# Staging the normalised activations of the later norms in PSUM banks instead of the SBUF buffer HF

A Trainium2 kernel in raw Bass, reviewed for correctness before it was run.

## The reference

~~~python
import math
import jax, jax.numpy as jnp
from jax import lax
import numpy as np
D_MODEL = 1024
BATCH = 1
SEQ = 1024
DEPTH = 2
SSD_HEADS = 8
SSD_HEAD_DIM = 64
SSD_GROUPS = 2
SSD_STATE = 128
SSD_CONV = 5
SSD_CHUNK = 128
SSD_INNER = SSD_HEADS * SSD_HEAD_DIM
SSD_XBC = SSD_INNER + 2 * SSD_GROUPS * SSD_STATE
GMLP_GROUPS = 4
GMLP_GROUP_DIM = 64
GMLP_WIDTH = GMLP_GROUPS * GMLP_GROUP_DIM
GMLP_CHUNK = 128
ATTN_HEADS = 4
ATTN_HEAD_DIM = 64
ATTN_WIDTH = ATTN_HEADS * ATTN_HEAD_DIM
ATTN_WINDOWS = (128, 512, 2048)
ATTN_DILATIONS = (1, 4, 16)
REL_BUCKETS = 32
REL_MAX_DISTANCE = 1024
MIX_WIDTH = SSD_INNER + GMLP_WIDTH + ATTN_WIDTH
IN_WIDTHS = (SSD_XBC, SSD_INNER, 2 * SSD_HEADS, GMLP_WIDTH, GMLP_WIDTH, ATTN_WIDTH, ATTN_WIDTH, ATTN_WIDTH)
IN_WIDTH = SSD_XBC + SSD_INNER + 2 * SSD_HEADS + 2 * GMLP_WIDTH + 3 * ATTN_WIDTH
FFN_DIM = 2816
FFN_CONV = 3
NORM_EPS = 1e-6
NEG_INF = -1e30
kernel_name = 'hybrid_ssd_gmlp_dilated_attn_encoder'
def rmsnorm(x, g):
    xf = x.astype(jnp.float32)
    y = xf * lax.rsqrt(jnp.mean(xf * xf, axis=-1, keepdims=True) + NORM_EPS)
    return (y * g.astype(jnp.float32)).astype(x.dtype)
def dwconv_centred(x, w, b):
    k, c = w.shape
    y = lax.conv_general_dilated(x, w[:, None, :].astype(x.dtype), window_strides=(1,),
                                 padding=[(k // 2, k // 2)],
                                 dimension_numbers=('NWC', 'WIO', 'NWC'),
                                 feature_group_count=c)
    return y + b
def ssd_chunked(x, dt, a_neg, bm, cm):
    b, s, g, hg, p = x.shape
    n = bm.shape[-1]
    q = SSD_CHUNK
    nc = s // q
    xdt = (x.astype(jnp.float32) * dt[..., None]).reshape(b, nc, q, g, hg, p)
    acs = jnp.cumsum((dt * a_neg).reshape(b, nc, q, g, hg), axis=2)
    bc = bm.astype(jnp.float32).reshape(b, nc, q, g, n)
    cc = cm.astype(jnp.float32).reshape(b, nc, q, g, n)
    tri = jnp.tril(jnp.ones((q, q), dtype=bool))
    seg = acs[:, :, :, None] - acs[:, :, None, :]
    decay_in = jnp.exp(jnp.where(tri[:, :, None, None], seg, NEG_INF))
    cb = jnp.einsum('bctgn,bcsgn->bctsg', cc, bc)
    y_diag = jnp.einsum('bctsg,bctsgh,bcsghp->bctghp', cb, decay_in, xdt)
    decay_out = jnp.exp(acs[:, :, -1:] - acs)
    states = jnp.einsum('bcsgn,bcsgh,bcsghp->bcghpn', bc, decay_out, xdt)
    chunk_decay = jnp.exp(acs[:, :, -1])
    def step(h, inp):
        st, dec = inp
        return h * dec[..., None, None] + st, h
    h0 = jnp.zeros((b, g, hg, p, n), jnp.float32)
    _, prev = lax.scan(step, h0, (jnp.moveaxis(states, 1, 0), jnp.moveaxis(chunk_decay, 1, 0)))
    prev = jnp.moveaxis(prev, 0, 1)
    y_off = jnp.einsum('bctgn,bcghpn,bctgh->bctghp', cc, prev, jnp.exp(acs))
    return (y_diag + y_off).reshape(b, s, g, hg, p)
def ssd_mixer(xbc, z, dt_raw, conv_w, conv_b, dt_bias, a_log, d_skip, out_gain):
    b, s, _ = xbc.shape
    hg = SSD_HEADS // SSD_GROUPS
    xbc_c = jax.nn.silu(dwconv_centred(xbc, conv_w, conv_b))
    xs, bm, cm = jnp.split(xbc_c, [SSD_INNER, SSD_INNER + SSD_GROUPS * SSD_STATE], axis=-1)
    xs = xs.reshape(b, s, SSD_GROUPS, hg, SSD_HEAD_DIM)
    bm = bm.reshape(b, s, SSD_GROUPS, SSD_STATE)
    cm = cm.reshape(b, s, SSD_GROUPS, SSD_STATE)
    dt = jax.nn.softplus(dt_raw.astype(jnp.float32).reshape(b, s, 2, SSD_HEADS)
                         + dt_bias.astype(jnp.float32)).reshape(b, s, 2, SSD_GROUPS, hg)
    a_neg = -jnp.exp(a_log.astype(jnp.float32)).reshape(2, SSD_GROUPS, hg)
    flip = lambda t: jnp.flip(t, axis=1)
    y_fwd = ssd_chunked(xs, dt[:, :, 0], a_neg[0], bm, cm)
    y_bwd = flip(ssd_chunked(flip(xs), flip(dt[:, :, 1]), a_neg[1], flip(bm), flip(cm)))
    y = y_fwd + y_bwd + d_skip.astype(jnp.float32).reshape(SSD_GROUPS, hg)[..., None] * xs
    y = y.reshape(b, s, SSD_INNER) * jax.nn.silu(z.astype(jnp.float32))
    y = rmsnorm(y.reshape(b, s, SSD_GROUPS, SSD_INNER // SSD_GROUPS),
                out_gain.reshape(SSD_GROUPS, SSD_INNER // SSD_GROUPS))
    return y.reshape(b, s, SSD_INNER).astype(xbc.dtype)
def gmlp_mixer(u, v, v_gain, w_s, b_s):
    b, s, _ = u.shape
    nc = s // GMLP_CHUNK
    u = jax.nn.gelu(u)
    v = rmsnorm(jax.nn.gelu(v), v_gain)
    vc = v.reshape(b, nc, GMLP_CHUNK, GMLP_GROUPS, GMLP_GROUP_DIM)
    mixed = jnp.einsum('gts,bcsge->bctge', w_s, vc) + jnp.swapaxes(b_s, 0, 1)[:, :, None]
    return u * mixed.reshape(b, s, GMLP_WIDTH)
def rel_bucket(rel):
    nb = REL_BUCKETS // 2
    max_exact = nb // 2
    n = jnp.abs(rel)
    large = max_exact + (jnp.log(jnp.maximum(n, 1).astype(jnp.float32) / max_exact)
                         / math.log(REL_MAX_DISTANCE / max_exact) * (nb - max_exact)).astype(jnp.int32)
    large = jnp.minimum(large, nb - 1)
    return jnp.where(rel > 0, nb, 0) + jnp.where(n < max_exact, n, large)
def dilated_branch(q, k, v, window, dil, rel_table):
    b, s, h, e = q.shape
    half = window // (2 * dil)
    length = s // dil
    nb = -(-length // half)
    lp = nb * half
    def residues(t):
        return t.reshape(b, length, dil, h, e).transpose(0, 2, 1, 3, 4)
    def key_blocks(t):
        tp = jnp.pad(residues(t), ((0, 0), (0, 0), (half, lp - length + half), (0, 0), (0, 0)))
        tp = tp.reshape(b, dil, nb + 2, half, h, e)
        return jnp.concatenate([tp[:, :, i:i + nb] for i in range(3)], axis=3)
    qb = jnp.pad(residues(q), ((0, 0), (0, 0), (0, lp - length), (0, 0), (0, 0))).reshape(b, dil, nb, half, h, e)
    kb = key_blocks(k)
    vb = key_blocks(v)
    rel = jnp.arange(3 * half)[None, :] - half - jnp.arange(half)[:, None]
    bias = jnp.transpose(rel_table[rel_bucket(rel * dil)], (2, 0, 1)).astype(jnp.float32)
    key_pos = jnp.arange(nb)[:, None] * half - half + jnp.arange(3 * half)[None, :]
    mask = (jnp.abs(rel) <= half)[None] & ((key_pos >= 0) & (key_pos < length))[:, None, :]
    logits = jnp.einsum('brcthe,brcshe->brchts', qb, kb).astype(jnp.float32) * (e ** -0.5) + bias
    logits = jnp.where(mask[:, None], logits, NEG_INF)
    lse = jax.nn.logsumexp(logits, axis=-1)
    probs = jnp.exp(logits - lse[..., None]).astype(v.dtype)
    out = jnp.einsum('brchts,brcshe->brcthe', probs, vb).reshape(b, dil, lp, h, e)[:, :, :length]
    out = out.transpose(0, 2, 1, 3, 4).reshape(b, s, h, e)
    lse = lse.transpose(0, 1, 2, 4, 3).reshape(b, dil, lp, h)[:, :, :length]
    lse = lse.transpose(0, 2, 1, 3).reshape(b, s, h)
    return out, lse
def attn_mixer(q, k, v, q_gain, k_gain, rel_table):
    b, s, _ = q.shape
    q = rmsnorm(q.reshape(b, s, ATTN_HEADS, ATTN_HEAD_DIM), q_gain)
    k = rmsnorm(k.reshape(b, s, ATTN_HEADS, ATTN_HEAD_DIM), k_gain)
    v = v.reshape(b, s, ATTN_HEADS, ATTN_HEAD_DIM)
    outs, lses = [], []
    for window, dil in zip(ATTN_WINDOWS, ATTN_DILATIONS):
        o, l = dilated_branch(q, k, v, window, dil, rel_table)
        outs.append(o)
        lses.append(l)
    weights = jax.nn.softmax(jnp.stack(lses), axis=0)
    out = jnp.sum(weights[..., None] * jnp.stack(outs).astype(jnp.float32), axis=0)
    return out.reshape(b, s, ATTN_WIDTH).astype(v.dtype)
def conv_ffn(x, w_up, conv_w, conv_b, w_down):
    hid = dwconv_centred(x @ w_up, conv_w, conv_b)
    gate, val = jnp.split(hid, 2, axis=-1)
    return (jax.nn.silu(gate) * val) @ w_down
def setup_inputs(seed: int = 0) -> dict:
    key = jax.random.key(seed)
    ks = jax.random.split(key, 24)
    nrm = lambda k, shape, scale: jax.random.normal(k, shape, jnp.float32) * scale
    dt0 = jnp.exp(jax.random.uniform(ks[5], (DEPTH, 2, SSD_HEADS), jnp.float32,
                                     math.log(1e-3), math.log(1e-1)))
    return {
        'x': nrm(ks[0], (BATCH, SEQ, D_MODEL), 1.0),
        'mix_norm_gain': 1.0 + nrm(ks[1], (DEPTH, D_MODEL), 0.02),
        'w_in': nrm(ks[2], (DEPTH, D_MODEL, IN_WIDTH), D_MODEL ** -0.5),
        'ssd_conv_w': nrm(ks[3], (DEPTH, SSD_CONV, SSD_XBC), SSD_CONV ** -0.5),
        'ssd_conv_b': nrm(ks[4], (DEPTH, SSD_XBC), 0.02),
        'ssd_dt_bias': dt0 + jnp.log(-jnp.expm1(-dt0)),
        'ssd_a_log': jnp.log(jax.random.uniform(ks[6], (DEPTH, 2, SSD_HEADS), jnp.float32, 1.0, 16.0)),
        'ssd_d': 1.0 + nrm(ks[7], (DEPTH, SSD_HEADS), 0.02),
        'ssd_out_gain': 1.0 + nrm(ks[8], (DEPTH, SSD_INNER), 0.02),
        'gmlp_v_gain': 1.0 + nrm(ks[9], (DEPTH, GMLP_WIDTH), 0.02),
        'gmlp_w_s': nrm(ks[10], (DEPTH, GMLP_GROUPS, GMLP_CHUNK, GMLP_CHUNK), GMLP_CHUNK ** -0.5),
        'gmlp_b_s': 1.0 + nrm(ks[11], (DEPTH, GMLP_GROUPS, GMLP_CHUNK), 0.02),
        'attn_q_gain': 1.0 + nrm(ks[12], (DEPTH, ATTN_HEAD_DIM), 0.02),
        'attn_k_gain': 1.0 + nrm(ks[13], (DEPTH, ATTN_HEAD_DIM), 0.02),
        'rel_bias_table': nrm(ks[14], (REL_BUCKETS, ATTN_HEADS), 0.2),
        'w_out': nrm(ks[15], (DEPTH, MIX_WIDTH, D_MODEL), MIX_WIDTH ** -0.5),
        'ffn_norm_gain': 1.0 + nrm(ks[16], (DEPTH, D_MODEL), 0.02),
        'ffn_w_up': nrm(ks[17], (DEPTH, D_MODEL, 2 * FFN_DIM), D_MODEL ** -0.5),
        'ffn_conv_w': nrm(ks[18], (DEPTH, FFN_CONV, 2 * FFN_DIM), FFN_CONV ** -0.5),
        'ffn_conv_b': nrm(ks[19], (DEPTH, 2 * FFN_DIM), 0.02),
        'ffn_w_down': nrm(ks[20], (DEPTH, FFN_DIM, D_MODEL), FFN_DIM ** -0.5),
    }
def reference(x, mix_norm_gain, w_in, ssd_conv_w, ssd_conv_b, ssd_dt_bias, ssd_a_log, ssd_d,
              ssd_out_gain, gmlp_v_gain, gmlp_w_s, gmlp_b_s, attn_q_gain, attn_k_gain,
              rel_bias_table, w_out, ffn_norm_gain, ffn_w_up, ffn_conv_w, ffn_conv_b, ffn_w_down):
    split_points = np.cumsum(IN_WIDTHS)[:-1].tolist()
    for l in range(DEPTH):
        h = rmsnorm(x, mix_norm_gain[l])
        proj = h @ w_in[l]
        xbc, z, dt_raw, gu, gv, q, k, v = jnp.split(proj, split_points, axis=-1)
        y_ssd = ssd_mixer(xbc, z, dt_raw, ssd_conv_w[l], ssd_conv_b[l], ssd_dt_bias[l],
                          ssd_a_log[l], ssd_d[l], ssd_out_gain[l])
        y_gmlp = gmlp_mixer(gu, gv, gmlp_v_gain[l], gmlp_w_s[l], gmlp_b_s[l])
        y_attn = attn_mixer(q, k, v, attn_q_gain[l], attn_k_gain[l], rel_bias_table)
        y = jnp.concatenate([y_ssd, y_gmlp.astype(x.dtype), y_attn], axis=-1)
        x = x + y @ w_out[l]
        x = x + conv_ffn(rmsnorm(x, ffn_norm_gain[l]), ffn_w_up[l], ffn_conv_w[l],
                         ffn_conv_b[l], ffn_w_down[l])
    return x
_drawn_inputs = setup_inputs
def setup_inputs(seed=0):
    import zlib
    import numpy as np
    out = dict(_drawn_inputs(seed))
    spreads = {}
    factors = {'ssd_d': 7.777,
     'ssd_out_gain': 3.649,
     'gmlp_v_gain': 7.428,
     'gmlp_b_s': 7.479,
     'attn_q_gain': 8.0,
     'attn_k_gain': 8.0,
     'rel_bias_table': 4.821,
     'ffn_norm_gain': 3.344,
     'ffn_conv_b': 3.377}
    for name, (base, spread) in spreads.items():
        noise = np.random.default_rng([zlib.crc32(name.encode()), seed]).standard_normal(out[name].shape)
        drawn = base * np.exp(spread * noise) if base else spread * noise
        out[name] = __import__('jax').numpy.asarray(drawn.astype(out[name].dtype))
    for name, factor in factors.items():
        out[name] = (out[name] * factor).astype(out[name].dtype)
    return out
~~~

## The kernel before

This version passed the check below.

Parts that the change does not touch are left out, as marked.

~~~python
import concourse.bass as bass
from concourse import mybir
from contextlib import ExitStack
import numpy as np
F32 = mybir.dt.float32
F32R = mybir.dt.float32r
ALU = mybir.AluOpType
ACT = mybir.ActivationFunctionType
AX = mybir.AxisListType
P = 128
DEPTH, SEQ, DM = 2, 1024, 1024
KT = DM // P
NT = SEQ // P
HALF = 512
HEADS, HD, GROUPS, STATE = 8, 64, 2, 128
INNER = HEADS * HD
XBC_T = (INNER + 2 * GROUPS * STATE) // P
CONV = 5
GG, GW = 4, 256
AH_, AD, AW = 4, 64, 256
FFN = 2816
FT = FFN // P
UC = 256
NG = FFN // UC
XBC_U = XBC_T * P // UC
QKV_U, TOK_U = 3, 4
IN_U = QKV_U + XBC_U + TOK_U
OUT_U = DM // UC
UNITS = IN_U + OUT_U + 3 * NG
SLOTS = 2
DTW = 16
W_PITCH = (UC + DTW, UC)
W_AT = (0, KT * (UC + DTW))
EPS = 1e-6
NBUCK = 32
STEPS = NT * AH_
LINKS = NT - 1
G_FIRST = 2 * KT
G_HEAVY = (6, 11, 16, 21, 25, 30)
G_STEP = [10, 12, 10, 10] + [9 if j in G_HEAVY else 7 if j < G_HEAVY[0] else 6 for j in range(4, STEPS)]
G_LAST = 10
G_AT = [G_FIRST + sum(G_STEP[:j]) for j in range(STEPS + 1)]
assert G_AT[STEPS] + G_LAST == STEPS * KT
def gates_done(first, end):
    return range(first // KT, end // KT)
A_XBC = QKV_U * NT
A_TOK = A_XBC + 2 * XBC_T
A_UP = A_TOK + TOK_U * NT
A_FILLS = A_UP + 8 * NG
A_BANK = ([0, 1, 2, 5, 3, 4, 6, 0] + [(1, 2, 0)[i % 3] for i in range(2 * NT)]
          + [i % 2 for i in range(2 * XBC_T + TOK_U * NT)])
B_FILLS = 4 * OUT_U + 16 * NG
BF = 2 * KT
W_ORDER = [(dt, th) for part in range(2) for th in range(2) for dt in range(part * 4, part * 4 + 4)]
T_ORDER = [(dt, th) for th in range(2) for dt in range(KT)]
def norm_order(n):
    return W_ORDER if n % 2 else T_ORDER
def norm_sums(n):
    seen, out = set(), []
    for i, (_, th) in enumerate(norm_order(n)):
        if th in seen:
            out.append(i)
        seen.add(th)
    return out
def norm_done(n, th):
    return 1 + max(j for j, i in enumerate(norm_sums(n)) if norm_order(n)[i][1] == th)
XT_BANK = (3, 4, 6, 7)
def bank_used(f):
    return max([0] + [g + 1 for g in range(f) if A_BANK[g] == A_BANK[f]])
SUMS = 2 * (KT - 1)
NB = (3, 7)
_PARTS = [("mix_gain", KT), ("ffn_gain", KT), ("conv_w", XBC_T * CONV), ("conv_b", XBC_T),
          ("dt_bias", 16), ("a_log", 16), ("d_skip", HEADS), ("out_gain", INNER), ("v_gain", GW),
          ("b_s", GG), ("q_gain", 1), ("k_gain", 1), ("w_s", GG * P), ("w_dt", KT * 16),
          ("ffn_conv", 2 * FT * 4)]
PAR = {}
_at = 0
for _n, _w in _PARTS:
    PAR[_n] = (_at, _w)
    _at += _w
NPAR = _at
class Steps:
    def __init__(self, eng, sem, per_pass):
        self.eng, self.sem, self.per = eng, sem, per_pass
    def begin(self, n):
        self.base, self.k = n * self.per, 0
    def then(self, ins):
        ins.then_inc(self.sem, 1)
        self.k += 1
        self.eng.wait_ge(self.sem, self.base + self.k)
    def end(self):
        assert self.k == self.per, f"{self.sem}: {self.k} steps, not {self.per}"
def trunk(nc, xT, xtok, wst, params, consts, onehot, lnrow, table, outT):
    xspill = nc.dram_tensor("xspill", (P, KT, SEQ), F32, kind="Internal").ap()
    xbc_d = nc.dram_tensor("xbc_d", (NT, P, XBC_T, P), F32, kind="Internal").ap()
    tok_d = nc.dram_tensor("tok_d", (TOK_U - 1, P, NT, UC), F32, kind="Internal").ap()
    row_d = nc.dram_tensor("row_d", (AH_, 2 * SEQ), F32, kind="Internal").ap()
    toe_d = nc.dram_tensor("toe_d", (AH_, P * (2 * SEQ + 1)), F32, kind="Internal").ap()
    toe_rows = toe_d.rearrange("h (p n) -> p h n", p=P)[:, :, 0:2 * SEQ]
    toe_cols = toe_d[:, 0:P * 2 * SEQ].rearrange("h (p n) -> p h n", p=P)
    with ExitStack() as ctx:
        top = [-(-nc.sbuf_base // 32) * 32]
        def place(name, shape, at=None, dt=F32):
            size = 4 * int(np.prod(shape[1:]))
            if at is None:
                at = top[0]
                top[0] += -(-size // 32) * 32
            return nc.alloc_sbuf_tensor_at(name, shape, dt, offset=at)
        RAW = place("RAW", [P, 2, 1024])
        WH = place("WH", [P, W_AT[1] + 2048], dt=F32R)
        WL = place("WL", [P, W_AT[1] + 2048], dt=F32R)
        PARM = place("PARM", [P, NPAR])
        CST = place("CST", [P, 4 * P + 20])
        QSL = place("QSL", [P, AH_, P], top[0], F32R)
        U = place("U", [P, NT, 16])
        LDT = place("LDT", [P, NT, 16])
        DT = place("DT", [P, NT, 16])
        ACS = place("ACS", [P, NT, 16])
        VS = place("VS", [P, P], top[0])
        DEC = place("DEC", [P, NT, 16])
        GSQ = place("GSQ", [P, UC], top[0])
        SPL = place("SPL", [P, NT, 16])
        DTA = place("DTA", [P, NT, 16])
        EACS = place("EACS", [P, NT, 16])
        CDEC = place("CDEC", [P, NT, 16])
        WST = place("WST", [P, NT, 16])
        EA = place("EA", [P, 16])
        VSS = place("VSS", [P, NT])
        VR = place("VR", [P, NT])
        MN = place("MN", [P, AH_], top[0])
        RSUM = place("RSUM", [P, 2, AH_], top[0] + 32)
        YSS = place("YSS", [P, NT, 2])
        RC = place("RC", [P, AH_], top[0])
        YR = place("YR", [P, NT, 2])
        MS = place("MS", [P, 2, 4], top[0])
        IR = place("IR", [P, 2, 4], top[0] + 32)
        FOLD = place("FOLD", [P, AD], top[0])
        QSS = place("QSS", [P, 2, NT * AH_])
        TAB = place("TAB", [NBUCK, AH_], top[0])
        NACS = place("NACS", [P, NT, 16])
        QGN = place("QGN", [P, 1])
        ident, tri_f, tri_b, ones = (CST[:, i * P:(i + 1) * P] for i in range(4))
        fourth, fours = CST[:, 4 * P:4 * P + 4], CST[:, 4 * P + 4:4 * P + 20]
        def par_(name, a=0, b=None):
            at, w = PAR[name]
            return PARM[:, at + a:at + (w if b is None else b)]
        h_at = top[0]
        top[0] += 2 * KT * SEQ * 4
        HH = place("HH", [P, KT, SEQ], h_at, F32R)
        HL = place("HL", [P, KT, SEQ], h_at + KT * SEQ * 4, F32R)
        x_at = top[0]
        top[0] += KT * SEQ * 4
        X = place("X", [P, KT, SEQ], x_at)
        KX = place("KX", [P, AH_, SEQ], x_at, F32R)
        QH = place("QH", [P, AH_, SEQ], x_at + 4 * AH_ * SEQ, F32R)
        YT = place("YT", [P, NT, INNER + GW], x_at)
        YA = place("YA", [P, 2, SEQ], x_at + 4 * NT * (INNER + GW))
        u_at = top[0]
        assert u_at + 57376 <= nc.sbuf_top, (u_at + 57376, nc.sbuf_top)
        ACC = place("ACC", [P, SEQ], u_at + 16384)
        SQ = place("SQ", [P, 4, HALF], u_at + 24576)
        HF = place("HF", [P, 4, HALF], u_at + 32768)
        ROW = place("ROW", [AH_, 2 * SEQ], u_at + 40992)
        OH = place("OH", [NBUCK, 2 * SEQ], u_at + 49184)
        XTOK = place("XTOK", [P, NT, DM], u_at)
        SQT = place("SQT", [P, 2, DM], u_at + 32768)
        KN = place("KN", [P, NT, AW], u_at)
        QN = place("QN", [P, NT, AW], u_at + 8192)
        VX = place("VX", [P, NT, AH_, 2 * AD], u_at + 16384, F32R)
        JUNK8 = place("JUNK8", [P, NT, AW], u_at + 32768)
        PAD = place("PAD", [P, 2, SEQ + 4], u_at + 32768)
        CV = place("CV", [P, 2, SEQ], u_at + 40992)
        KL = place("KL", [P, 2, SEQ], u_at + 49184, F32R)
        QL = place("QL", [P, 2, SEQ], u_at + 49184, F32R)
        TOE = place("TOE", [P, 2, SEQ], u_at)
        PTX = place("PTX", [P, 2, NT, P], u_at + 8192, F32R)
        LG = place("LG", [P, 2, SEQ], u_at + 32768)
        ST = place("ST", [P, 2, 4, UC], u_at + 40992)
        SEG1 = place("SEG1", [P, 4, 4, P], u_at)
        YN = place("YN", [P, 2, INNER], u_at + 20480)
        ZG = place("ZG", [P, 2, 3, UC], u_at + 8192)
        JUNK = place("JUNK", [P, GROUPS, 256], u_at + 16384)
        XBS = place("XBS", [P, 2, XBC_T, P], u_at + 49184)
        XBR = place("XBR", [P, 2, XBC_T, P], u_at)
        AHI = [place(f"AHI{i}", [P, 2, SEQ], u_at + i * 40992, F32R) for i in range(2)]
        ALO = [place(f"ALO{i}", [P, 2, SEQ], u_at + 8192 + i * 40992, F32R) for i in range(2)]
        FPAD = place("FPAD", [P, 2, SEQ + 2], u_at + 16384)
        CVG = place("CVG", [P, 2, SEQ], u_at + 24608)
        CVV = place("CVV", [P, 2, SEQ], u_at + 32800)
# ... lines 190 to 195 left out
        BW = work("BW", [P, NT, INNER])
        CURF = work("CURF", [P, INNER])
        XS = work("XS", [P, 2, INNER])
        BC = work("BC", [P, 2, GROUPS, P])
        XW = work("XW", [P, INNER])
        seg_at = m_at[0]
        SEG = [work("SEG0", [P, 4, 4, P]), SEG1]
        XWA = place("XWA", [P, 2, INNER], seg_at)
        BSTA = place("BSTA", [P, 2, GROUPS * STATE], seg_at + 2 * 4 * INNER)
# ... lines 205 to 207 left out
        MHL = place("MHL", [P, 2, 4, P], m_at[0], F32R)
        IDR = place("IDR", [P, P], m_at[0] + 4096, F32R)
        FAR = place("FAR", [P, 2, P], m_at[0] + 4608, F32R)
        SEL = place("SEL", [P, 16], m_at[0] + 5632, F32R)
        GRP = place("GRP", [P, GG], m_at[0] + 5696, F32R)
        BST = place("BST", [P, P], m_at[0] + 5728, F32R)
        assert m_at[0] + 6240 <= x_at, (m_at[0] + 6240 - x_at)
        PS = ctx.enter_context(nc.psum_tensor("PS", [P, 8, HALF], F32))
        def sem(name):
            return ctx.enter_context(nc.semaphore(name))
# ... lines 218 to 227 left out
        inv_ready, rs_ready, nb_ready, ib_ready = sem("inv_ready"), sem("rs_ready"), sem("nb_ready"), sem("ib_ready")
        hf_ready, hh_ready, h_ready = sem("hf_ready"), sem("hh_ready"), sem("h_ready")
        norm_step, settled = sem("norm_step"), sem("settled")
        x_spilled, y_out = sem("x_spilled"), sem("y_out")
# ... lines 232 to 249 left out
        ab_full, curf_ready, y12_done, gt_done = sem("ab_full"), sem("curf_ready"), sem("y12_done"), sem("gt_done")
        far_ready, ldt_ready = sem("far_ready"), sem("ldt_ready")
        exp_ready, w_masked, yo_full, sf_full = sem("exp_ready"), sem("w_masked"), sem("yo_full"), sem("sf_full")
        xw_ready, yd_full, yz_ready, yss_ready = sem("xw_ready"), sem("yd_full"), sem("yz_ready"), sem("yss_ready")
        vn_ready, mx_full, chunk_done, chunk_step = sem("vn_ready"), sem("mx_full"), sem("chunk_done"), sem("chunk_step")
        yinv_ready, yr_ready, yr_step = sem("yinv_ready"), sem("yr_ready"), sem("yr_step")
        qsq_ready, qinv_ready, st_done = sem("qsq_ready"), sem("qinv_ready"), sem("st_done")
        qr_ready, qn_ready, qt_full, qt_ready, q_step = (
            sem("qr_ready"), sem("qn_ready"), sem("qt_full"), sem("qt_ready"), sem("q_step"))
        toe_full = [sem("toe_full0"), sem("toe_full1")]
        qh_ready, kx_in, qx_in = sem("qh_ready"), sem("kx_in"), sem("qx_in")
        y2_ready, bst_zero = sem("y2_ready"), sem("bst_zero")
        vh_ready, qs_ready, vo_ready, fold_done = sem("vh_ready"), sem("qs_ready"), sem("vo_ready"), sem("fold_done")
        s_full, lg_ready, pr_ready = sem("s_full"), sem("lg_ready"), sem("pr_ready")
        pt_full, pta_ready, ptd_ready, av_done = sem("pt_full"), sem("pta_ready"), sem("ptd_ready"), sem("av_done")
        att_done, att_step = sem("att_done"), sem("att_step")
        yn_ready, yt_full, yh_ready, yl_ready = sem("yn_ready"), sem("yt_full"), sem("yh_ready"), sem("yl_ready")
        f_tap, f_conv, f_silu, f_hi, act_ready, f_step = (
            sem("f_tap"), sem("f_conv"), sem("f_silu"), sem("f_hi"), sem("act_ready"), sem("f_step"))
        block = ctx.enter_context(nc.Block())
        def settle(eng):
            eng.sem_inc(settled, 1)
        def bank(b, n=1):
            return PS[:, b, :] if n == 1 else PS[:, b:b + n, :].rearrange("p a b -> p (a b)")
        def half(th):
            return slice(th * HALF, (th + 1) * HALF)
        def own(h):
            return slice(AD * (h % 2), AD * (h % 2) + AD)
        def weight_block(w, s, a, n):
            at = W_AT[s] + a // UC * W_PITCH[s] + a % UC
            return w[:, at:at + n]
        def dt_weights(w):
            return w[:, 0:W_AT[1]].rearrange("p (k n) -> p k n", k=KT)[:, :, UC:UC + DTW]
        def per_head(t, w=HD):
            return t.unsqueeze(2).to_broadcast((P, t.shape[1], w))
        def back(i):
            return XBS[:, i % 4] if i % 4 < 2 else XBR[:, i % 2]
        @block.sync
        def _(sp):
            def weights(l, first, last):
                def unit(u):
                    for hf in range(2):
                        sp.wait_ge(w_ready, (l * UNITS + u) * 2 + hf + 1)
                        sp.dma_start(RAW[:, hf, :], wst[l * UNITS + u, hf]).then_inc(raw_full[hf], 16)
                if last - first == 1:
                    unit(first)
                else:
                    settle(sp)
                    with sp.Fori(first, last) as u:
# ... lines 299 to 372 left out
            for th, k in ((0, slice(0, KT)), (1, slice(0, 4)), (1, slice(4, KT))):
                sp.wait_ge(b_free, BF + 4 + DEPTH * B_FILLS - 16 + KT * th + k.stop)
                sp.dma_start(outT[:, k, half(th)], X[:, k, half(th)]).then_inc(y_out, 16)
            sp.wait_ge(y_out, 48)
        @block.gpsimd
        def _(pool):
            pool.sem_inc(w_ready, 2)
            with pool.Fori(0, DEPTH * UNITS // SLOTS) as r:
                for s in range(SLOTS):
                    for hf in range(2):
# ... lines 383 to 391 left out
                        pool.wait_ge(hi_done, n + 1)
                        nc.gpsimd.tensor_tensor(lo, raw, hi.bitcast(F32), ALU.subtract).then_inc(w_ready, 1)
        @block.tensor
        def _(pe):
            def mm3(out, ws, xs, first, last, before=None):
                (wh, wl), (xh, xl) = ws, xs
                ins = nc.tensor.matmul(out, wh, xh, start=first, stop=False)
                if before is not None:
                    ins.then_inc(before, 1)
                nc.tensor.matmul(out, wh, xl, start=False, stop=False)
# ... lines 402 to 419 left out
            def columns_tile_late(s, ct, th, bank_n, low_ready):
# ... lines 421 to 429 left out
                return last
            def columns_tile(u, s, ct, th, bank_n, begins, at=None, between=None):
                tok = half(th)
                for k in range(KT):
# ... lines 434 to 444 left out
            def first_unit(l, u, s, n0, n):
                unit_ready(l, u)
                pe.wait_ge(a_free, n0 + 4)
                for th in range(2):
                    for k in range(KT):
                        if th == 0 and k == 4:
                            norm_spread(n, 1)
                        if th == 0 and k == 6:
                            norm_back(n, 1)
                        pe.wait_ge(h_ready, (2 * n + th) * KT + k + 1)
                        for ct in range(2):
                            last = mm3(bank(2 * ct + th), wtile(s, k * UC + ct * P),
# ... lines 457 to 479 left out
            def keys_unit(l, a0):
# ... lines 481 to 483 left out
                for th in range(2):
                    for k in range(KT):
                        if th == 0 and k == 2:
                            norm_spread(n, 1)
                        if th == 0 and k == 5:
                            norm_back(n, 1)
                        pe.wait_ge(h_ready, (2 * n + th) * KT + k + 1)
                        for t in range(th * 4, th * 4 + 4):
                            if k == 0:
# ... lines 493 to 496 left out
            def first_keys_unit():
                def turn(i):
# ... lines 499 to 502 left out
                    if i >= 4:
                        pe.wait_ge(h_ready, i - 3)
                    for t in range(4):
                        last = nc.tensor.transpose(PS[:, XT_BANK[i % 4], t * P:(t + 1) * P],
# ... lines 507 to 511 left out
                for th in range(2):
                    for k in range(KT):
                        if th == 0 and k in (0, 4):
                            pe.wait_ge(w_ready, 2 + 1 + k // 4)
                        pe.wait_ge(h_ready, th * KT + k + 1 if th == 0 or k else 2 * KT)
                        for t in range(th * 4, th * 4 + 4):
                            if k == 0:
# ... lines 519 to 533 left out
            for l in range(DEPTH):
# ... lines 535 to 789 left out
                for i, (dt, th) in enumerate(W_ORDER):
# ... lines 791 to 805 left out
                    follows = i in (6, 8, 14)
                    at, between = {12: (4, norm_spread), 13: (4, norm_back)}.get(i, (None, None))
                    columns_tile(u, s, ct, th, 4 + i % 4, follows, at, between and (lambda: between(n, 0))
                                 ).then_inc(b_full, 1)
# ... lines 810 to 814 left out
                def down(g, unit, s, spread=False):
# ... lines 816 to 818 left out
                    for i, (dt, th) in enumerate(T_ORDER):
                        if spread and i == 10:
                            norm_spread(2 * l + 2, 0)
                        if spread and i == 13:
                            norm_back(2 * l + 2, 0)
                        tok = half(th)
                        pe.wait_ge(b_free, BF + n0 + i + 1)
                        for k in range(2):
                            last = mm3(bank(4 + i % 4), wtile(s, k * 1024 + dt * P),
                                       (AHI[g % 2][:, k, tok], ALO[g % 2][:, k, tok]), k == 0, k == 1,
                                       w_used if i == k == 0 else None)
                        last.then_inc(b_full, 1)
                f0 = IN_U + OUT_U
# ... lines 832 to 839 left out
                    up(NG - 1, UNITS - 4 + part, (UNITS + part) % SLOTS, part)
                down(NG - 2, UNITS - 2, UNITS % SLOTS)
                down(NG - 1, UNITS - 1, (UNITS - 1) % SLOTS, l + 1 < DEPTH)
        @block.scalar
        def _(act):
            A = nc.scalar.activation
            def squares(n, b_value, first, end):
                for i in range(first, end):
                    dt, th = norm_order(n)[i]
                    act.wait_ge(b_free, b_value + i + 1)
                    to = ACC[:, half(th)]
                    if i in norm_sums(n):
                        j = norm_sums(n).index(i)
                        if j >= 4:
                            act.wait_ge(sq_used, (n - 1) * SUMS + j - 3)
                        to = SQ[:, j % 4, :]
                    A(to, X[:, dt, half(th)], ACT.Square).then_inc(sq_ready, 1)
            def root(n, th):
                act.wait_ge(inv_ready, 2 * (n - 1) + th + 1)
                A(IR[:, th], MS[:, th], ACT.Sqrt).then_inc(rs_ready, 1)
            def high_norm(n, th, first, end):
                for k in range(first, end):
                    i = (2 * n + th) * KT + k
                    act.wait_ge(hf_ready, i + 1 - 2 * KT)
                    A(HH[:, k, half(th)], HF[:, i % 4, :], ACT.Copy).then_inc(hh_ready, 1)
            def token_out(l, f):
                act.wait_ge(a_full, l * A_FILLS + f + 1)
                m, t = divmod(f, NT)
                if m < 2:
                    A((KN, QN)[m][:, t, :], PS[:, A_BANK[f], 0:AW], ACT.Copy).then_inc(a_free, 1)
                else:
                    A(VX[:, t, :, 0:AD], PS[:, A_BANK[f], 0:AW].rearrange("p (h e) -> p h e", h=AH_), ACT.Copy
                      ).then_inc(vh_ready, 1)
            def first_norm():
                def square(t):
                    act.wait_ge(x_in[t if t < 4 else 2 + t // 2], 16)
                    if t >= 2:
                        act.wait_ge(xsq_act, t - 1 if t < 4 else t // 2 + 2)
                    A(SQT[:, t % 2], XTOK[:, t], ACT.Square, accum_out=MS[:, t // 4, t % 4:t % 4 + 1]
                      ).then_inc(xsq_act, 1)
                def token_root(p):
                    th, q = divmod(p, 2)
                    act.wait_ge(x_inv, p + 1)
                    A(IR[:, th, 2 * q:2 * q + 2], MS[:, th, 2 * q:2 * q + 2], ACT.Sqrt).then_inc(x_rs, 1)
                def token_scaled(t):
                    act.wait_ge(x_rs, t // 2 + 1)
                    A(XTOK[:, t], XTOK[:, t], ACT.Copy, scale=IR[:, t // 4, t % 4:t % 4 + 1]).then_inc(xn_act, 1)
                def high_turned(i):
                    th, k = divmod(i, KT)
                    act.wait_ge(xt_full, i + 1)
                    A(HH[:, k, half(th)], bank(XT_BANK[i % 4]), ACT.Copy, scale=par_("mix_gain", k, k + 1)
                      ).then_inc(hh_ready, 1)
                for t in range(4):
                    square(t)
# ... lines 894 to 944 left out
            for l in range(DEPTH):
# ... lines 946 to 956 left out
                def heads_high(f):
                    act.wait_ge(qt_full, l * 4 + f + 1)
                    for h in range(f % 2 * 2, f % 2 * 2 + 2):
                        A((KX, QH)[f // 2][own(h), h, :], bank(6, 2)[own(h)], ACT.Copy,
                          scale=(par_("k_gain"), QGN)[f // 2][own(h)]).then_inc(qh_ready, 1)
                def keys_low():
# ... lines 963 to 985 left out
                def tap(ti):
                    if ti >= 2:
                        act.wait_ge(conv_done, l * XBC_T + ti - 1)
                    for th in range(2):
                        act.wait_ge(a_full, a0 + A_XBC + 2 * ti + th + 1)
                        A(PAD[:, ti % 2, 2 + th * HALF:2 + (th + 1) * HALF], bank(th), ACT.Copy).then_inc(a_free, 1)
                    act.wait_ge(a_free, 4 + a0 + A_XBC + 2 * ti + 2)
                    if ti >= 2:
# ... lines 994 to 1043 left out
                def evac(j):
                    act.wait_ge(pt_full, sb + j + 1)
                    if j:
                        act.wait_ge(av_done, sb + j)
                    A(PTX[:, 0].rearrange("p a b -> p (a b)"), bank(4, 2), ACT.Copy).then_inc(pta_ready, 1)
                def dense_out(j):
                    q, t = divmod(j, 4)
# ... lines 1051 to 1055 left out
                    act.wait_ge(a_full, a0 + A_TOK + j + 1)
                    A(ST[:, q % 2, t, :], PS[:, A_BANK[A_TOK + j], 0:UC], ACT.Copy).then_inc(a_free, 1)
                def gate(q):
                    act.wait_ge(a_free, 4 + a0 + A_TOK + 4 * q + 4)
# ... lines 1060 to 1084 left out
                for i in range(LINKS):
                    n, par = l * LINKS + i, (i + 1) % 2
                    act.wait_ge(ra_t_full, n + 1)
                    A(BSTA[:, par, :], PS[:, 1 + 3 * par, 0:GROUPS * STATE], ACT.Copy).then_inc(ra_bst, 1)
                    if i == 0:
                        gate(7)
                    if i == 2:
                        A(IDR[:], ident, ACT.Copy)
                        A(SEL[:], fours, ACT.Copy)
                        A(GRP[:], fourth, ACT.Copy)
                        act.wait_ge(rows_full, l + 1)
                        for h in range(4):
                            last = A(MHL[:, :, h, :], PS[:, 6, 0:2 * P].rearrange("p (a n) -> p a n", a=2), ACT.Copy,
                                     scale=fourth[:, h:h + 1])
                        act.wait_ge(bst_zero, l + 1)
                        for low in range(2):
                            rows = slice(64 * low, 64 * low + GG)
                            last = A(BST[rows], PS[rows, 6, 2 * P:3 * P], ACT.Copy)
                        last.then_inc(far_step, 1)
                    if 1 <= i <= 4:
# ... lines 1105 to 1117 left out
                def v_scaled(c):
                    if c % 4 == 0:
                        act.wait_ge(vg_ready, l * 2 + c // 4 + 1)
                    A(ST[:, c // 4, c % 4, :], ST[:, c // 4, c % 4, :], ACT.Copy, scale=VR[:, c:c + 1]
                      ).then_inc(vn_ready, 1)
                act.wait_ge(vr_ready, l + 1)
                act.wait_ge(ldt_ready, l + 1)
                act.wait_ge(far_ready, l + 1)
                for c in range(NT):
                    n, par = l * NT + c, c % 2
                    act.wait_ge(t_full, n + 1)
                    act.wait_ge(yz_ready, n + 1)
                    A(XS[:, par], bank(0), ACT.Copy).then_inc(xs_ready, 1)
                    act.wait_ge(w_masked, 2 + n * 2)
                    if c:
                        act.wait_ge(sf_full, l * LINKS + c)
                    A(BC[:].rearrange("p a g n -> p (a g n)"), bank(1), ACT.Copy).then_inc(bst_ready, 1)
                    for j in range(4):
                        g, d = divmod(j, 2)
# ... lines 1137 to 1146 left out
                    if c < LINKS:
                        act.wait_ge(yo_full, n + 1)
                        act.wait_ge(chunk_done, 1 + n)
                        for h in range(HEADS):
                            cols = slice(h * HD, (h + 1) * HD)
                            last = A(Y2[:, cols], PS[:, 6, cols], ACT.Copy, scale=EACS[:, c, 8 + h:9 + h])
                        last.then_inc(y2_ready, 1)
                    if c:
# ... lines 1155 to 1158 left out
                for c in range(NT):
# ... lines 1160 to 1164 left out
                    act.wait_ge(yt_full, 2 + l * NT + c + 1)
                    A(HH[:, :, c * P:(c + 1) * P], bank(2 * (c % 2), 2).rearrange("p (k n) -> p k n", k=KT), ACT.Copy
                      ).then_inc(yh_ready, 1)
                nc.scalar.preload_act_table(ACT.Sqrt)
                ffn_norm(2 * l + 1, 4 + b0 + BF)
                for g in range(NG):
                    n = l * NG + g
                    af = a0 + A_UP + g * 8
                    def take(x):
                        part, ct = divmod(x, 2)
                        act.wait_ge(f_conv, 1 + n * 4 + max(x - 1, 0))
                        for th in range(2):
                            f = 2 * x + th
                            act.wait_ge(a_full, af + f + 1)
                            A(FPAD[:, x % 2, 1 + th * HALF:1 + (th + 1) * HALF], bank(f % 4), ACT.Copy
                              ).then_inc(a_free, 1)
                        act.wait_ge(a_free, 4 + af + 2 * x + 2)
# ... lines 1182 to 1190 left out
                    def high(ct):
                        act.wait_ge(f_conv, 1 + n * 4 + 3 + ct)
                        if ct == 0 and g >= 2:
                            act.wait_ge(b_full, b0 + 4 * OUT_U + (g - 1) * 16)
                        A(AHI[g % 2][:, ct, :], CVV[:, ct, :], ACT.Copy).then_inc(f_hi, 1)
                    take(0)
                    take(1)
                    silu(0)
                    take(2)
                    silu(1)
                    take(3)
                    high(0)
                    high(1)
        @block.vector
        def _(dve):
            TT, STT, TS = nc.vector.tensor_tensor, nc.vector.scalar_tensor_tensor, nc.vector.tensor_scalar
            def total(n, i):
                th = norm_order(n)[i][1]
                j = norm_sums(n).index(i)
                dve.wait_ge(sq_ready, (n - 1) * 16 + i + 1)
                if j:
                    dve.wait_ge(sq_used, (n - 1) * SUMS + j)
                TT(ACC[:, half(th)], ACC[:, half(th)], SQ[:, j % 4, :], ALU.add).then_inc(sq_used, 1)
            def mean(n, th):
                dve.wait_ge(nb_ready, 2 * (n - 1) + th + 1)
                TS(MS[:, th], PS[:, NB[th], 0:8:2], 1.0 / DM, EPS, ALU.mult, ALU.add).then_inc(norm_step, 1)
                dve.wait_ge(norm_step, 2 * (n - 1) + th + 1)
                nc.vector.reciprocal(MS[:, th], MS[:, th]).then_inc(inv_ready, 1)
            def scaled(n, th, k):
                i = (2 * n + th) * KT + k
                if k == 0:
                    dve.wait_ge(ib_ready, 2 * (n - 1) + th + 1)
                dve.wait_ge(h_ready, i - 3)
                gain = par_("ffn_gain" if n % 2 else "mix_gain")
                STT(HF[:, i % 4, :], X[:, k, half(th)], gain[:, k:k + 1], bank(NB[th]), ALU.mult, ALU.mult
                    ).then_inc(hf_ready, 1)
            def low_norm(n, th, k):
                i = (2 * n + th) * KT + k
                dve.wait_ge(hh_ready, i + 1)
                TT(HL[:, k, half(th)], HF[:, i % 4, :], HH[:, k, half(th)].bitcast(F32), ALU.subtract
                   ).then_inc(h_ready, 1)
            def scale_on(n, th, first, end):
                for k in range(first, end):
                    if k < KT:
                        scaled(n, th, k)
                    if k:
                        low_norm(n, th, k - 1)
            def first_norm():
                def square(t):
                    dve.wait_ge(x_in[2 + t // 2], 16)
                    nc.vector.tensor_tensor_reduce(
                        out=HF[:, 0:2].rearrange("p a n -> p (a n)"), in0=XTOK[:, t], in1=XTOK[:, t],
                        scale=1.0, scalar=0.0, op0=ALU.mult, op1=ALU.add,
                        accum_out=MS[:, 1, t % 4:t % 4 + 1]).then_inc(xsq_dve, 1)
                def token_mean(p):
                    th, q = divmod(p, 2)
                    ms = MS[:, th, 2 * q:2 * q + 2]
                    dve.wait_ge(xsq_act, (2, 4, 5, 6)[p])
                    if th:
                        dve.wait_ge(xsq_dve, q + 1)
                    TS(ms, ms, 1.0 / DM, EPS, ALU.mult, ALU.add).then_inc(x_step, 1)
                    dve.wait_ge(x_step, p + 1)
                    nc.vector.reciprocal(ms, ms).then_inc(x_inv, 1)
                def token_scaled(t):
                    dve.wait_ge(x_rs, t // 2 + 1)
                    TS(XTOK[:, t], XTOK[:, t], IR[:, t // 4, t % 4:t % 4 + 1], None, ALU.mult).then_inc(xn_dve, 1)
                def low_turned(i):
                    th, k = divmod(i, KT)
                    dve.wait_ge(hh_ready, i + 1)
                    gain = par_("mix_gain", k, k + 1)
                    STT(HL[:, k, half(th)], bank(XT_BANK[i % 4]), gain, HH[:, k, half(th)].bitcast(F32),
                        ALU.mult, ALU.subtract).then_inc(h_ready, 1)
                token_mean(0)
                token_scaled(0)
# ... lines 1265 to 1328 left out
            for l in range(DEPTH):
                a0, b0 = l * A_FILLS, l * B_FILLS
                if l == 0:
                    first_norm()
                    dve.sem_inc(b_free, BF)
                dve.wait_ge(h_ready, (2 * l + 1) * 2 * KT)
                w_dt = par_("w_dt").rearrange("p (k e) -> p k e", k=KT)
                nc.vector.tensor_copy(dt_weights(WH), w_dt).then_inc(pad_zero, 1)
                dve.wait_ge(pad_zero, 4 * l + 1)
                TT(dt_weights(WL), w_dt, dt_weights(WH).bitcast(F32), ALU.subtract).then_inc(wdt_ready, 1)
                TS(QGN[:], par_("q_gain"), -(AD ** -0.5), None, ALU.mult)
                if l == 0:
                    dve.wait_ge(row_ps, 1)
                    dve.wait_ge(oh_in, 48)
                    STT(ROW[:], PS[0:AH_, 4:8, :].rearrange("p a b -> p (a b)"), -1.0, ROW[:], ALU.mult, ALU.add
                        ).then_inc(row_sb, 1)
                def value_low(t):
# ... lines 1346 to 1349 left out
                    TT(VX[:, t, :, AD:2 * AD], PS[:, A_BANK[2 * NT + t], 0:AW].rearrange("p (h e) -> p h e", h=AH_),
                       VX[:, t, :, 0:AD].bitcast(F32), ALU.subtract).then_inc(a_free, 1)
                def heads_low(f):
                    lo, hi, gain = ((KL, KX, par_("k_gain")), (QL, QH, QGN))[f // 2]
                    for x in range(2):
                        h = f % 2 * 2 + x
                        dve.wait_ge(qh_ready, l * 2 * AH_ + 2 * f + x + 1)
                        STT(lo[own(h), h // 2, :], bank(6, 2)[own(h)], gain[own(h)],
                            hi[own(h), h, :].bitcast(F32), ALU.mult, ALU.subtract).then_inc(qt_ready, 1)
                step = Steps(dve, q_step, 4)
                step.begin(l)
# ... lines 1361 to 1412 left out
                nc.vector.tensor_scalar_max(U[:], DT[:], 1.2e-38)
                TT(DEC[:], tot, ACS[:], ALU.subtract).then_inc(acs_ready, 1)
                conv5(2)
                dve.wait_ge(acst_full, l + 1)
# ... lines 1417 to 1419 left out
                dstep.end()
                TT(NACS[:], LDT[:], ACS[:], ALU.subtract).then_inc(ldt_ready, 1)
                for ti in range(3, XBC_T - 1):
                    conv5(ti)
# ... lines 1424 to 1437 left out
                def evac(j):
                    dve.wait_ge(pta_ready, sb + j + 1)
                    TT(PTX[:, 1].rearrange("p a b -> p (a b)"), bank(4, 2),
                       PTX[:, 0].rearrange("p a b -> p (a b)").bitcast(F32), ALU.subtract).then_inc(ptd_ready, 1)
                def low_query(j):
                    i, h = divmod(j, AH_)
# ... lines 1444 to 1609 left out
                def low_part(c):
                    dve.wait_ge(yh_ready, 1 + l * NT + c + 1)
                    cols = slice(c * P, (c + 1) * P)
                    TT(HL[:, :, cols], bank(2 * (c % 2), 2).rearrange("p (k n) -> p k n", k=KT),
                       HH[:, :, cols].bitcast(F32), ALU.subtract).then_inc(yl_ready, 1)
                normalise(2)
                for c in range(NT):
# ... lines 1617 to 1628 left out
                ffn_norm(2 * l + 1, lambda i: add(i, b0, W_ORDER))
                dve.wait_ge(h_ready, (2 * l + 2) * 2 * KT)
                for x in range(2):
                    nc.vector.memset(FPAD[:, x, 0:1], 0.0)
# ... lines 1633 to 1761 left out
def kernel(**inputs):
# ... lines 1763 to 1773 left out
    aps = [nc.dram_tensor(k, v.shape, F32, kind="ExternalInput").ap() for k, v in arrays.items()]
    out = nc.dram_tensor("outT", (P, KT, SEQ), F32, kind="ExternalOutput").ap()
# ... lines 1776 to 1780 left out
~~~

## The change

In the norms after the first one, VectorE writes the scaled fp32 activations, ScalarE rounds them into HH, and VectorE subtracts to get HL. The change stages those fp32 values in PSUM banks wherever two are idle, so that ScalarE reads them from the memory it sits closest to. `norm_bank` chooses the pair of banks by norm, half and parity of `k`. The second half of the mix norm, where no pair is free, keeps the four-deep HF ring. The reuse wait in `scaled` is tightened from four buffers to two.

~~~diff
--- before.py
+++ after.py
@@ -64,8 +64,12 @@
     return out
 def norm_done(n, th):
     return 1 + max(j for j, i in enumerate(norm_sums(n)) if norm_order(n)[i][1] == th)
 XT_BANK = (3, 4, 6, 7)
+def norm_bank(n, th, k):
+    if n % 2:
+        return 4 if k % 2 else 1 + 4 * th
+    return None if th else 4 + 2 * (k % 2)
 def bank_used(f):
     return max([0] + [g + 1 for g in range(f) if A_BANK[g] == A_BANK[f]])
 SUMS = 2 * (KT - 1)
 NB = (3, 7)
@@ -270,8 +274,11 @@
         def settle(eng):
             eng.sem_inc(settled, 1)
         def bank(b, n=1):
             return PS[:, b, :] if n == 1 else PS[:, b:b + n, :].rearrange("p a b -> p (a b)")
+        def normed(n, th, k):
+            b = norm_bank(n, th, k)
+            return HF[:, k % 4, :] if b is None else bank(b)
         def half(th):
             return slice(th * HALF, (th + 1) * HALF)
         def own(h):
             return slice(AD * (h % 2), AD * (h % 2) + AD)
@@ -860,9 +867,9 @@
             def high_norm(n, th, first, end):
                 for k in range(first, end):
                     i = (2 * n + th) * KT + k
                     act.wait_ge(hf_ready, i + 1 - 2 * KT)
-                    A(HH[:, k, half(th)], HF[:, i % 4, :], ACT.Copy).then_inc(hh_ready, 1)
+                    A(HH[:, k, half(th)], normed(n, th, k), ACT.Copy).then_inc(hh_ready, 1)
             def token_out(l, f):
                 act.wait_ge(a_full, l * A_FILLS + f + 1)
                 m, t = divmod(f, NT)
                 if m < 2:
@@ -1219,16 +1226,16 @@
             def scaled(n, th, k):
                 i = (2 * n + th) * KT + k
                 if k == 0:
                     dve.wait_ge(ib_ready, 2 * (n - 1) + th + 1)
-                dve.wait_ge(h_ready, i - 3)
+                dve.wait_ge(h_ready, i - 1 if norm_bank(n, th, k) else i - 3)
                 gain = par_("ffn_gain" if n % 2 else "mix_gain")
-                STT(HF[:, i % 4, :], X[:, k, half(th)], gain[:, k:k + 1], bank(NB[th]), ALU.mult, ALU.mult
+                STT(normed(n, th, k), X[:, k, half(th)], gain[:, k:k + 1], bank(NB[th]), ALU.mult, ALU.mult
                     ).then_inc(hf_ready, 1)
             def low_norm(n, th, k):
                 i = (2 * n + th) * KT + k
                 dve.wait_ge(hh_ready, i + 1)
-                TT(HL[:, k, half(th)], HF[:, i % 4, :], HH[:, k, half(th)].bitcast(F32), ALU.subtract
+                TT(HL[:, k, half(th)], normed(n, th, k), HH[:, k, half(th)].bitcast(F32), ALU.subtract
                    ).then_inc(h_ready, 1)
             def scale_on(n, th, first, end):
                 for k in range(first, end):
                     if k < KT:
~~~

## The check

The check is the build for the chip, then a run in the instruction-level simulator with its race detector on. The run must end, and the outputs must be finite and agree with the reference within bounds. The ways it can end:

A. it passes
B. a data race: two accesses to the same memory (SBUF, PSUM or DRAM) that nothing orders, a PSUM bank conflict among them
C. a semaphore race: a wait that different increments can meet, or an increment or clear that is not ordered with a wait and can change what the wait sees
D. deadlock or hang: instructions wait on each other for ever, whether the build finds the cycle, the simulator stops, or the run times out
E. NaN or inf turns up in an output or on the way
F. wrong values: finite, but they differ from the reference by more than the check allows
G. a read of memory that was never written or still holds another tile's data, or an access out of bounds
H. the build refuses the kernel: no space, an operand or instruction that the hardware rules do not allow, or a check of the builder such as low-precision accumulation
I. the chip stops the program with an error

## The review, before the run

The riskiest question is who else owns banks 1, 4, 5 and 6 while the norm uses them.

**Odd n (FFN norm), th 0: banks 1 and 4.**
- The out projection writes `4 + i % 4`, so i = 12 uses bank 4 and i = 13, 14, 15 use banks 5, 6, 7.
- `norm_back` for th 0 runs inside tile 13. PE has therefore already finished writing bank 4, and tiles 13 to 15 stay off banks 1, 3 and 4.
- VectorE must read bank 4 in add(12) before `scaled(n, 0, 1)` overwrites it. Tile 12 completes well before `ib_ready`, so add-first is the natural order. Choosing bank 1 instead of 5 for this half fits an order where add(12) precedes the scaling and add(13) may not.
- Bank 1 last held the y transposes (`bank(2 * (c % 2), 2)`). Those are consumed before the out projection can finish.

**Odd n, th 1: banks 5 and 4.**
- `ib_ready` for th 1 needs every th 1 total. Each total follows a ScalarE square that waited on `b_free`, so adds 12 to 15 are complete.
- `first_unit` writes `bank(2 * ct + th)`: banks 0 and 2 for th 0, then 1 and 3 for th 1.
- PE first writes bank 1 after `h_ready` reaches (2n+1)·8 + 1. That covers every th 0 read of bank 1.
- The next PE writes to banks 4 and 5 come from `down(0)`, after PE has waited for all of `h_ready`.

**n = 2, th 0: banks 4 and 6.**
- `keys_unit` uses A_BANK 0, 1, 2, 5 for th 0 and 3, 4, 6, 0 for th 1. Banks 4 and 6 are free until `h_ready` passes the whole first half.
- The last `down` puts i = 12 on bank 4 and i = 14 on bank 6. `norm_back` is issued before tile 13, and tile 14 waits only for add(10).
- So `scaled(2, 0, 1)` is safe only if VectorE's program has add(14) before it. VectorE's `mix_norm` body is not shown. This is the place that deserves the least trust.
- A weaker form of the doubt is VectorE's read in add(14), or add(12) for bank 4, followed by its own write with only program order between them.

**n = 2, th 1.** It stays on HF with `i - 3`. HF aliases CVV, but the first HF write now comes later than before, so the alias is no worse.

**Semaphore counts.**
- `h_ready` reaches i' + 1 after `low_norm(i')`. A two-deep ring needs `low_norm(i-2)`, hence `i - 1`, which is exact.
- For i = base + 2 the wait is base + 1, met by `low_norm(0)`. `scale_on` issues that before `scaled(2)`, so no cycle is added inside a half.
- Across halves, `scaled(n, 1, 0)` needs `low_norm(n, 0, 6)` and `scaled(n, 1, 1)` needs `low_norm(n, 0, 7)`. Both come earlier in the natural order.
- `norm_bank` never returns 0, so its use as a truth value is right.
- No increment was added or removed.

**Collisions inside the pipeline.** ScalarE reads the bank of k while VectorE reads or rewrites the bank of k-1. `low_norm(k)` waits on `hh_ready` before it reads. The broadcast stays in NB banks 3 and 7.

**Operand rules.** The Trainium skill's PSUM page allows a VectorE instruction one PSUM tensor input and requires 4-byte writes there. `scaled` reads X from SBUF and one NB bank, and writes fp32. `low_norm` reads one bank and HH from SBUF. Both are legal.

**Accumulation bits.** The same page says VectorE writes leave `has_written` alone. Later groups begin with `start=first`, so the staged data cannot leak into a sum.

**Shapes and numerics.** `bank(b)` and `HF[:, k % 4, :]` are both [128, 512] fp32. Since 8 divides every base, `k % 4` equals `i % 4`. Every staged element is written before it is read, and the arithmetic is unchanged.

The per-half, per-norm bank choice matches the visible PE schedule closely, which suggests the add order was also considered.

Chances: A 0.60, B 0.28, C 0.02, D 0.03, E 0.01, F 0.03, G 0.01, H 0.01, I 0.01.
Forecast: A.

## The result

The version failed with a data race.

~~~text
RaceCondition: Single-core race (core 0)
WRITE(PS) without proper synchronization with prior op READ(PS) which is DVE instruction #848, but this WRITE is only synchronized with DVE instructions through #846.
Prior Instruction I-20230 : DVE TensorTensor wait:S[b_full]>=191 out=[dt.float32@X_84_set+6656:[[8192, 128], [1, 512]]] in=[dt.float32@PS_set+3072:[[4096, 128], [1, 512]], dt.float32@X_84_set+6656:[[8192, 128], [1, 512]]] op=AluOpType.add  update:S[b_free]++1
Current Instruction I-20235 : DVE TensorScalarPtr wait:S[h_ready]>=32 out=[dt.float32@PS_set+3072:[[4096, 128], [1, 512]]] in=[dt.float32@X_84_set+1024:[[8192, 128], [1, 512]], dt.float32@PARM_52_set+1:[[1694, 128], [1, 1]], dt.float32@PS_set+1536:[[4096, 128], [1, 512]]] op0=AluOpType.mult reverse0=False op1=AluOpType.mult reverse1=False apply_transpose=False is_tensor_scalar_addr=False is_scalar_tensor_tensor=True is_tensor_tensor_scan=False negate_second_output=False  update:S[hf_ready]++1
~~~

## The repair

A later version passed the same check. Against the failing version:

~~~diff
--- before.py
+++ after.py
@@ -1219,18 +1219,20 @@
                     dve.wait_ge(sq_used, (n - 1) * SUMS + j)
                 TT(ACC[:, half(th)], ACC[:, half(th)], SQ[:, j % 4, :], ALU.add).then_inc(sq_used, 1)
             def mean(n, th):
                 dve.wait_ge(nb_ready, 2 * (n - 1) + th + 1)
                 TS(MS[:, th], PS[:, NB[th], 0:8:2], 1.0 / DM, EPS, ALU.mult, ALU.add).then_inc(norm_step, 1)
                 dve.wait_ge(norm_step, 2 * (n - 1) + th + 1)
                 nc.vector.reciprocal(MS[:, th], MS[:, th]).then_inc(inv_ready, 1)
             def scaled(n, th, k):
                 i = (2 * n + th) * KT + k
+                if n % 2 == 0 and (th, k) == (0, 1):
+                    dve.wait_ge(b_free, 4 + BF + n // 2 * B_FILLS - 1)
                 if k == 0:
                     dve.wait_ge(ib_ready, 2 * (n - 1) + th + 1)
                 dve.wait_ge(h_ready, i - 1 if norm_bank(n, th, k) else i - 3)
                 gain = par_("ffn_gain" if n % 2 else "mix_gain")
                 STT(normed(n, th, k), X[:, k, half(th)], gain[:, k:k + 1], bank(NB[th]), ALU.mult, ALU.mult
                     ).then_inc(hf_ready, 1)
             def low_norm(n, th, k):
                 i = (2 * n + th) * KT + k
                 dve.wait_ge(hh_ready, i + 1)
~~~

## Why

**The two instructions.** Bank b starts at element b × 512 of a PSUM partition, so `PS_set+3072` is bank 6.

The prior instruction is an add that reads bank 6 and writes X at 6656. That is 6 × 1024 + 512, so dt 6, th 1. In `T_ORDER` this is i = 8 + 6 = 14, and `down` places it on bank `4 + i % 4` = 6. Its wait agrees. `B_FILLS` is 4 × 4 + 16 × 11 = 192, so `b_full` 191 is the last fill but one of the layer, tile 14 of the last `down` in the first layer.

The current instruction is `scaled(2, 0, 1)`. It reads X at 1024 (k = 1, th = 0), the gain at PARM+1 and bank 3, which is `NB[0]`. Its wait is i - 1 with i = (2·2 + 0)·8 + 1 = 33, hence `h_ready` 32. It writes bank 6 because `norm_bank` returns `4 + 2 * (k % 2)` for an even norm's first half.

**Why nothing orders them.** Both run on VectorE, and the tool names the add as prior. This is a write after a read on one engine with only program order between the two.

The waits of `scaled` do not reach the add:
- `h_ready` ≥ 32 is met by the last `low_norm` of norm 1: (2·1 + 1)·8 + 7 + 1 = 32. That belongs to the previous norm.
- The `ib_ready` wait at k = 0 concerns the first half of the sum of squares. In `T_ORDER` that half is tiles 0 to 7, so the sum does not need tile 14.

The tool states the gap: the write is ordered after VectorE instructions through #846, and the read is #848. Before the change VectorE wrote this data to HF, so it never wrote bank 6 here. The edit tightened the `h_ready` wait for a two-deep ring, but that wait is counted for reuse among the staged tiles. Here it does not reach the add that reads the projection result that occupied the bank before.

**The repair.** It adds, for even n and (th, k) = (0, 1):

`dve.wait_ge(b_free, 4 + BF + n // 2 * B_FILLS - 1)`

For n = 2 this is 4 + 16 + 192 - 1 = 211. After the layer's 192 adds `b_free` stands at 212, the base being the 4 + `BF` that the other waits also use. Add 14 is the 191st, so it brings the count to exactly 211. VectorE therefore waits for the completion of its own read before it overwrites the bank. Add 15, on bank 7, is not demanded.

This is a real ordering of the two accesses, so it cures the race. Both added lines belong to the cure. The condition narrows it to the one place that needs it: with `DEPTH` 2, n = 2 is the only even norm that runs through `scaled`, since norm 0 has `first_norm`.

The bank choice, the `h_ready` waits and the operand changes in `high_norm` and `low_norm` stay as they were, and that version passed. So the other new bank uses, bank 4 in `scaled(2, 0, 0)` and banks 1, 4 and 5 in the odd norms, needed no further wait to pass the check.

**Not settled.** Which instruction is #846, and by which chain the write reached it, is not shown. The VectorE code that fixes where the adds stand among the scalings of norm 2 is left out too. Whether later faults lay behind this one is answered only by the repaired version's pass.

## On a chip

The checker certainly objects; harm on a chip is not shown. The Trainium skill's VectorE page measures stale data for a read that follows a write on that engine with no semaphore between, and gives no measurement for a write that follows a read, which is the case here. If the second instruction's first writes overtook the first one's last reads, the residual X would take wrong values, but nothing shown establishes that this happens.

## The review in hindsight

The review found the exact pair and then chose A. It wrote that "`scaled(2, 0, 1)` is safe only if VectorE's program has add(14) before it", and called "its own write with only program order between them" a "weaker form of the doubt". That form was the fault: add(14) did come first, and program order did not count.

The assumption left unchecked was that order in one engine's program settles an access pair. The visible code argues against it. `mean` has VectorE wait on its own `norm_step` before the reciprocal, and `Steps.then` follows each instruction with a wait on its own increment.

With that rule, the visible waits of `scaled(2, 0, 1)` could have been listed: `h_ready` 32 belongs to norm 1, and `ib_ready` for the first half concerns tiles 0 to 7. Neither requires tile 14. The omitted VectorE body might have held a further wait, so B was not certain, but it was better supported than A.

The semaphore counts for the two-deep ring, the operand rules and the PE side of the bank schedule were right. The closing sentence, that the close fit "suggests the add order was also considered", put trust in the design where a line of code was needed.

## What to carry to other kernels

When a buffer moves into a PSUM bank that held something else, look up each engine's last access to the old contents and find the wait or explicit drain that orders it before the first new write, even when both run on VectorE. A ring-reuse wait is counted for the ring's own tiles and need not cover the previous tenant. Work it out as a number: the count each such access brings its semaphore to, against the counts the writer has waited for.
